# A change to a kernel

A Trainium2 kernel in Tile. Each change is traced through the code before it is run; then its result is given, and at the end why.

## The inputs

From the reference program:

~~~python
D_MODEL = 1024
BATCH = 1
SEQ = 512
DEPTH = 2
HEAD_DIM = 64
N_HEADS_TOTAL = D_MODEL // HEAD_DIM
N_HEADS_A = N_HEADS_TOTAL // 4
N_HEADS_B = N_HEADS_TOTAL // 4
N_HEADS_C = N_HEADS_TOTAL // 2
N_KV_C = N_HEADS_C // 4
N_IDX_HEADS = 4
IDX_DIM = HEAD_DIM
TOPK_MAX = 256
WINDOW = 128
BLOCK = 128
ROPE_THETA = 10000.0
NORM_EPS = 1e-6
MIX_WIDTH = N_HEADS_TOTAL * HEAD_DIM
D_FF = -(-8 * D_MODEL // (3 * 256)) * 256
_COLS = (N_HEADS_A * HEAD_DIM, HEAD_DIM, HEAD_DIM,
         N_IDX_HEADS * IDX_DIM, IDX_DIM, N_IDX_HEADS,
         N_HEADS_B * HEAD_DIM, N_HEADS_B * HEAD_DIM, N_HEADS_B * HEAD_DIM,
         N_HEADS_C * HEAD_DIM, N_KV_C * HEAD_DIM, N_KV_C * HEAD_DIM)
IN_COLS = sum(_COLS)
CHUNK = 64
Q_BLOCK = 128
RMS_EPS = 1e-6
SUBLN_EPS = 1e-5
D_MIX = D_MODEL
D_FF_2 = 4 * D_MODEL
DA_WIDTH = D_MIX // 4
DA_V = 64
DA_HEADS = DA_WIDTH // DA_V
DA_QK = DA_V // 2
MLA_WIDTH = D_MIX // 4
MLA_V = 64
MLA_HEADS = MLA_WIDTH // MLA_V
MLA_NOPE = 64
def setup_inputs(seed=0):
    out = dict(first_inputs(seed))
    for name, value in second_inputs(seed + 1).items():
        if name != "x":
            out[name + "_2"] = value
    return out
def setup_inputs(seed=0):
    import zlib
    import numpy as np
    out = dict(_drawn_inputs(seed))
    spreads = {}
    factors = {'ln1': 3.907,
     'ln2': 6.288,
     'qn_a': 8.0,
     'kn_a': 8.0,
     'qn_c': 8.0,
     'kn_c': 8.0,
     'sinks': 22.199,
     'g_out': 5.52,
     'norm_g_2': 16.191,
     'diff_lambda_2': 8.0,
     'diff_subln_g_2': 200.0,
     'mla_q_norm_g_2': 64.0,
     'mla_kv_norm_g_2': 60.127,
     'conv_b_2': 60.176,
     'ssm_norm_g_2': 64.0,
     'b_ada_2': 3.57,
     'a_log_2': 2.69,
     'd_skip_2': 64.0}
    for name, (base, spread) in spreads.items():
        noise = np.random.default_rng([zlib.crc32(name.encode()), seed]).standard_normal(out[name].shape)
        drawn = base * np.exp(spread * noise) if base else spread * noise
        out[name] = jnp.asarray(drawn.astype(out[name].dtype))
    for name, factor in factors.items():
        out[name] = (out[name] * factor).astype(out[name].dtype)
    return out
~~~

## The kernel

This version passes the check below. Parts that the changes do not touch are left out, as marked.

~~~python
import math
from contextlib import ExitStack
import numpy as np
import concourse.bass as bass
import concourse.tile as tile
from concourse import mybir
from concourse._compat import with_exitstack
F32 = mybir.dt.float32
F32R = mybir.dt.float32r
BF16 = mybir.dt.bfloat16
I32 = mybir.dt.int32
AF = mybir.ActivationFunctionType
ALU = mybir.AluOpType
AX = mybir.AxisListType
P = 128
D = 1024
S = 512
NB = 4
KT = 8
DEPTH = 2
FF1 = 2816
FF2 = 4096
NF1 = FF1 // P
NF2 = FF2 // P
NSEL = 128
BIG = 1.0e30
EPS = 1e-6
A_CHUNKS = (("idx", 324), ("dsa", 384), ("sbv", 512), ("sbqk", 512), ("swq", 512))
B_CHUNKS = (("mla", 424), ("aqk", 512), ("vz", 384), ("zz", 384))
CHUNK1 = 8
CHUNK2 = 8
def _col_layout():
    names = []
    for l in range(DEPTH):
        names += [(f"ln1_{l}", 8), (f"ln2_{l}", 8), (f"bmod_{l}", 48), (f"gout_{l}", 8)]
    for l in range(DEPTH):
        names += [(f"bada_{l}", 48)] + [(f"ng{i}_{l}", 8) for i in range(4)]
        names += [(f"qng_{l}", 2), (f"kvng_{l}", 1), (f"woutg_{l}", 8), (f"convw_{l}", 24), (f"convb_{l}", 6)]
    off, o = {}, 0
    for n, w in names:
        off[n] = (o, w)
        o += w
    return off, o
def _row_layout():
    names = []
    for l in range(DEPTH):
        names += [(f"qna_{l}", 64), (f"kna_{l}", 64), (f"qnc_{l}", 64), (f"knc_{l}", 64), (f"sinks_{l}", 8)]
    for l in range(DEPTH):
        names += [(f"lam_{l}", 128), (f"dtb_{l}", 8), (f"alog_{l}", 8), (f"dskip_{l}", 8)]
    off, o = {}, 0
    for n, w in names:
        off[n] = (o, w)
        o += w
    return off, o
COLS, NCOLS = _col_layout()
ROWS, NROWS = _row_layout()
CONST_W = {"ident": 128, "cm": 512, "swm": 256, "sbm": 128, "tgt": 128, "tle": 128, "cosd": 256, "sins": 256,
           "invf": 16}
def _const_offsets():
    off, o = {}, 0
    for n, w in CONST_W.items():
        off[n] = (o, w)
        o += w
    return off, o
COFF, NCONST = _const_offsets()
# ... lines 66 to 68 left out
    def put(n, a):
        o, w = COFF[n]
        c[:, o:o + w] = a
    put("ident", np.eye(P, dtype=np.float32))
    cm = np.zeros((P, 512), np.float32)
    cm[:, 384:] = np.where(q[None, :] <= q[:, None], 0.0, -BIG)
    put("cm", cm)
    k2 = np.arange(2 * P)
    diff = q[:, None] + P - k2[None, :]
    put("swm", np.where((diff >= 0) & (diff < P), 0.0, -BIG))
    put("sbm", np.where(q[None, :] < q[:, None], 0.0, -BIG))
    put("tgt", (q[:, None] > q[None, :]).astype(np.float32))
    put("tle", (q[:, None] <= q[None, :]).astype(np.float32))
    inv = (1.0 / (np.float32(10000.0) ** (np.arange(0, 64, 2, dtype=np.float32) / np.float32(64)))).astype(np.float32)
    ang = (np.arange(S, dtype=np.float32)[:, None] * inv[None, :]).astype(np.float32)
    cos = np.cos(ang.astype(np.float64)).astype(np.float32).reshape(NB, P, 32)
    sin = np.sin(ang.astype(np.float64)).astype(np.float32).reshape(NB, P, 32)
    put("cosd", np.concatenate([cos, cos], -1).transpose(1, 0, 2).reshape(P, 256))
    put("sins", np.concatenate([-sin, sin], -1).transpose(1, 0, 2).reshape(P, 256))
    inv2 = (1.0 / (np.float32(10000.0) ** (np.arange(0, 32, 2, dtype=np.float32) / np.float32(32)))).astype(np.float32)
    put("invf", np.broadcast_to(inv2, (P, 16)))
    return c
class Net:
    def __init__(self, ctx, tc, io):
        self.tc, self.nc, self.io = tc, tc.nc, io
        ep = ctx.enter_context
        self.cp = ep(tc.tile_pool(name="const", bufs=1))
        self.xp = ep(tc.tile_pool(name="xres", bufs=1))
        self.hp = ep(tc.tile_pool(name="hT", bufs=2))
        self.wp = ep(tc.tile_pool(name="w", bufs=4))
        self.mp = ep(tc.tile_pool(name="mod", bufs=2))
        self.gp = ep(tc.tile_pool(name="grow", bufs=2))
        self.p4 = ep(tc.tile_pool(name="s4", bufs=9))
        self.p2 = ep(tc.tile_pool(name="s2", bufs=17))
        self.sm = ep(tc.tile_pool(name="small", bufs=16))
        self.ps = ep(tc.tile_pool(name="ps", bufs=6, space=bass.MemoryType.PSUM))
        self.po = ep(tc.tile_pool(name="po", bufs=2, space=bass.MemoryType.PSUM))
        self.dp = ep(tc.tile_pool(name="dr", bufs=2, space=bass.MemoryType.DRAM))
        self.uid = 0
        self.bgq = []
        self.setup()
    def nm(self, s):
        self.uid += 1
        return f"{s}_{self.uid}"
    def t4(self, shape=(P, 1024), dt=F32, name="t4"):
        return self.p4.tile(list(shape), dt, tag="s4", name=self.nm(name))
    def t2(self, shape=(P, 512), dt=F32, name="t2"):
        return self.p2.tile(list(shape), dt, tag="s2", name=self.nm(name))
    def tiny(self, shape, dt=F32, name="sm"):
        return self.sm.tile(list(shape), dt, tag="sm", name=self.nm(name))
    def bank(self, name="ps"):
        return self.ps.tile([P, 512], F32, tag="ps", name=self.nm(name))
    def obank(self, name="po"):
        return self.po.tile([P, 512], F32, tag="po", name=self.nm(name))
    def col(self, name):
        o, w = COLS[name]
        return self.cols[:, o:o + w]
    def row(self, name):
        o, w = ROWS[name]
        return self.rows[:, o:o + w]
    def const(self, name):
        o, w = COFF[name]
        return self.consts[:, o:o + w]
    def mm3(self, out, lh, ll, rh, rl, start, stop):
        mm = self.nc.tensor.matmul
        mm(out, lh, rh, start=start, stop=False)
        mm(out, lh, rl, start=False, stop=False)
        mm(out, ll, rh, start=False, stop=stop)
    def power(self, out, in_, p):
        n = in_.shape[-1]
        ex = {-0.5: self.exm}[p]
        self.nc.gpsimd.tensor_tensor(out, in_, ex[:, :n], op=ALU.pow)
    def setup(self):
        nc, io = self.nc, self.io
        self.x = [self.xp.tile([P, D], F32, name=f"x{t}") for t in range(NB)]
        for t in range(NB):
            nc.sync.dma_start(self.x[t], io["x"][t * P:(t + 1) * P, :])
        self.cols = self.cp.tile([P, NCOLS], F32, name="cols")
        nc.sync.dma_start(self.cols, io["cols"])
        self.consts = self.cp.tile([P, NCONST], F32, name="consts")
        nc.sync.dma_start(self.consts, io["consts"])
        self.rows = self.cp.tile([P, NROWS], F32, name="rows")
        r = io["rows"]
        nc.sync.dma_start(self.rows, bass.AP(tensor=r.tensor, offset=r.offset, ap=[[0, P], [1, NROWS]]))
        self.ident = self.const("ident")
        self.identb = self.cp.tile([P, P], BF16, name="identb")
        nc.vector.tensor_copy(self.identb, self.ident)
        self.sbmb = self.cp.tile([P, 4 * P], BF16, name="sbmb")
        nc.vector.tensor_copy(self.sbmb.rearrange("p (h n) -> p h n", n=P),
                              self.const("sbm")[:, None, :].to_broadcast([P, 4, P]))
        self.exm = self.cp.tile([P, 16], F32, name="exm")
        nc.vector.memset(self.exm, -0.5)
        self.modscr = self.cp.tile([P, D], F32, name="modscr")
        self.csil = {}
    def cond(self, blk):
        if blk in self.csil:
            return self.csil[blk]
        nc = self.nc
        c = self.io["c" if blk == 0 else "c2"]
        t = self.cp.tile([P, D], F32, tag="csil", name=self.nm("csil"))
        nc.sync.dma_start(t, bass.AP(tensor=c.tensor, offset=c.offset, ap=[[0, P], [1, D]]))
        nc.scalar.activation(t, t, AF.Silu)
        self.csil[blk] = t
        return t
    def mod_tile(self, lay, f):
        nc = self.nc
        blk = lay // DEPTH
        cs = self.cond(blk)
        m = self.mods[lay]
        w = self.mp.tile([P, D], F32, tag="modw", name=self.nm("modw"))
        nc.sync.dma_start(w, self.io["wmod"][lay, f])
        nc.vector.scalar_tensor_tensor(self.modscr, w, 1.0, cs, op0=ALU.mult, op1=ALU.mult, accum_out=m[:, f:f + 1])
    def mod_group(self, lay, g):
        nc = self.nc
        m = self.mods[lay]
        blk, l = divmod(lay, DEPTH)
        b = self.col(("bmod_%d" if blk == 0 else "bada_%d") % l)[:, g * 8:g * 8 + 8]
        mg = m[:, g * 8:g * 8 + 8]
        nc.vector.tensor_add(mg, mg, b)
        if g in (1, 4):
            gn = {(0, 1): "ln1_%d", (0, 4): "ln2_%d", (1, 1): "ng0_%d", (1, 4): "ng2_%d"}[blk, g] % l
            nc.vector.scalar_tensor_tensor(mg, mg, 1.0, self.col(gn), op0=ALU.add, op1=ALU.mult)
        elif g in (2, 5) and blk == 1:
            nc.vector.tensor_mul(mg, mg, self.col(("ng1_%d" if g == 2 else "ng3_%d") % l))
    def mod_list(self, lay, groups):
        out = []
        for g in groups:
            for i in range(8):
                out.append(lambda f=g * 8 + i: self.mod_tile(lay, f))
                if i == 7:
                    f0 = out.pop()
                    out.append(lambda f0=f0, g=g: (f0(), self.mod_group(lay, g)))
        return out
    def new_mods(self, lay):
        self.mods[lay] = self.cp.tile([P, 48], F32, tag=f"mods{lay % 2}", name=self.nm("mods"))
    def bg(self, n):
        for _ in range(n):
            if self.bgq:
                self.bgq.pop(0)()
    def gate_row(self, lay, g):
        nc = self.nc
        pt = self.bank("gr")
        nc.tensor.transpose(pt[:8, :P], self.mods[lay][:, g * 8:g * 8 + 8], self.ident)
        s = self.t2(name="gr")[:8, :P]
        nc.vector.tensor_copy(s, pt[:8, :P])
        d = self.dp.tile([8, P], F32, tag="gd", name=self.nm("gd"))
        nc.sync.dma_start(d, s)
        r = self.gp.tile([P, D], F32, tag="grow", name=self.nm("grow"))
        nc.sync.dma_start(r, bass.AP(tensor=d.tensor, offset=d.offset, ap=[[0, P], [1, D]]))
        return r
    def unit(self, src, n, gains=None, prio=600):
        nc = self.nc
        with self.tc.high_priority(offset=prio):
            raw = self.wp.tile([P, 1024], F32, tag="raw", name=self.nm("raw"))
            nc.sync.dma_start(raw[:, :n], src[:, :n])
            hi = self.wp.tile([P, 1024], F32R, tag="whi", name=self.nm("whi"))
            lo = self.wp.tile([P, 1024], F32R, tag="wlo", name=self.nm("wlo"))
            if gains is None:
                nc.scalar.copy(hi[:, :n], raw[:, :n])
                nc.vector.tensor_sub(lo[:, :n], raw[:, :n], hi[:, :n].bitcast(F32))
            else:
                w = n // len(gains)
                for i, g in enumerate(gains):
                    a = slice(i * w, (i + 1) * w)
                    nc.scalar.activation(hi[:, a], raw[:, a], AF.Copy, scale=g)
                    nc.vector.scalar_tensor_tensor(lo[:, a], raw[:, a], g, hi[:, a].bitcast(F32),
                                                   op0=ALU.mult, op1=ALU.subtract)
        return hi, lo
    def hl(self):
        h = self.hp.tile([P, NB, KT, P], F32R, tag="hT", name=self.nm("hThi"))
        l = self.hp.tile([P, NB, KT, P], F32R, tag="hT", name=self.nm("hTlo"))
        return h, l
    def norm_T(self, lay, ga, gb):
# ... lines 242 to 244 left out
        for t in range(NB):
            xs = self.t4(name="xs")
            ss = self.tiny([P, 1])
            nc.scalar.activation(xs, self.x[t], AF.Square, accum_out=ss)
            r = self.tiny([P, 1])
            nc.gpsimd.tensor_scalar(r, ss, 1.0 / D, EPS, op0=ALU.mult, op1=ALU.add)
            self.power(r, r, -0.5)
            nc.vector.tensor_scalar_mul(xs, self.x[t], r)
            for h in range(2):
# ... lines 254 to 258 left out
                for k in range(4):
                    kk = h * 4 + k
                    a = m[:, ga * 8 + kk:ga * 8 + kk + 1]
                    b = m[:, gb * 8 + kk:gb * 8 + kk + 1]
                    sl = slice(k * P, (k + 1) * P)
                    if k % 2 == 0:
                        nc.vector.tensor_scalar(v[:, sl], pt[:, sl], a, b, op0=ALU.mult, op1=ALU.add)
                    else:
                        nc.scalar.activation(v[:, sl], pt[:, sl], AF.Identity, scale=a, bias=b)
                hs = hh[:, t, h * 4:h * 4 + 4, :].rearrange("p k n -> p (k n)")
                ls = hlo[:, t, h * 4:h * 4 + 4, :].rearrange("p k n -> p (k n)")
# ... lines 270 to 272 left out
    def proj(self, src, base, ncols, hT, consume, gains=None, bg=0):
        ps = [self.bank("pj") for _ in range(NB)]
        hh, hlo = hT
        for u in range(4):
            wh, wl = self.unit(src[base + u], 2 * ncols, gains=gains and gains[2 * u:2 * u + 2])
            for t in range(NB):
                for i in range(2):
                    k = 2 * u + i
                    self.mm3(ps[t][:, :ncols], hh[:, t, k, :], hlo[:, t, k, :], wh[:, i * ncols:(i + 1) * ncols],
                             wl[:, i * ncols:(i + 1) * ncols], k == 0, k == KT - 1)
            self.bg(bg)
        for t in range(NB):
            consume(t, ps[t])
    def rope(self, src, nh, C, Sn, half, out, eng=None):
        nc = self.nc
        w = 2 * half
        t1 = self.t2(name="rp1")[:, :nh * w].rearrange("p (h d) -> p h d", d=w)
        t2 = self.t2(name="rp2")[:, :nh * w].rearrange("p (h d) -> p h d", d=w)
        nc.vector.tensor_tensor(t1, src, C[:, None, :].to_broadcast([P, nh, w]), op=ALU.mult)
        nc.vector.tensor_tensor(t2[:, :, :half], src[:, :, half:], Sn[:, None, :half].to_broadcast([P, nh, half]),
                                op=ALU.mult)
        nc.vector.tensor_tensor(t2[:, :, half:], src[:, :, :half], Sn[:, None, half:].to_broadcast([P, nh, half]),
                                op=ALU.mult)
        (eng or nc.vector).tensor_tensor(out, t1, t2, op=ALU.add)
    def rstd(self, src, nh, w, out, eps=EPS):
        nc = self.nc
        sq = self.t2(name="sq")
        nc.scalar.activation(sq[:, :nh * w], src, AF.Square)
        nc.vector.tensor_reduce(out, sq[:, :nh * w].rearrange("p (h d) -> p h d", d=w), axis=AX.X, op=ALU.add)
        nc.gpsimd.tensor_scalar(out, out, 1.0 / w, eps, op0=ALU.mult, op1=ALU.add)
        self.power(out, out, -0.5)
    def transposes(self, pairs, bank):
        for i, ap in enumerate(pairs):
            self.nc.tensor.transpose(bank[:, i * P:(i + 1) * P], ap, self.ident)
    def finish(self, o, t, c0, yT, nh=4, sums=None, eps=EPS, gain=1.0, norm=True):
# ... lines 308 to 332 left out
    def put_yT(self, y, n, t, c0, yT):
        nc = self.nc
        yh, yl = yT
        pt = self.bank("yt")
        nk = n // P
        self.transposes([y[:, i * P:(i + 1) * P] for i in range(nk)], pt)
        k0 = c0 // P
        hs = yh[:, t, k0:k0 + nk, :].rearrange("p k n -> p (k n)")
        ls = yl[:, t, k0:k0 + nk, :].rearrange("p k n -> p (k n)")
        nc.scalar.copy(hs, pt[:, :n])
        nc.vector.tensor_sub(ls, pt[:, :n], hs.bitcast(F32))
    def b1_attention(self, lay, hT):
        nc, tc, io = self.nc, self.tc, self.io
# ... lines 346 to 348 left out
        def gained(gname):
            g = self.row(gname)
            tt = self.t2(name="gt")
            Ct = tt[:, 0:256].rearrange("p (t d) -> p t d", d=64)
            St = tt[:, 256:512].rearrange("p (t d) -> p t d", d=64)
            nc.gpsimd.tensor_tensor(Ct, cosd, g[:, None, :].to_broadcast([P, NB, 64]), op=ALU.mult)
            nc.gpsimd.tensor_tensor(St[:, :, :32], sins[:, :, :32], g[:, None, 32:].to_broadcast([P, NB, 32]),
                                    op=ALU.mult)
            nc.gpsimd.tensor_tensor(St[:, :, 32:], sins[:, :, 32:], g[:, None, :32].to_broadcast([P, NB, 32]),
                                    op=ALU.mult)
            return Ct, St
        W = io["win1"]
# ... lines 361 to 364 left out
        def take_idx(t, ps):
            r = self.t2(name="ri")
            src = ps[:, :320].rearrange("p (h d) -> p h d", d=64)
            self.rope(src, 5, cosd[:, t, :], sins[:, t, :], 32, r[:, :320].rearrange("p (h d) -> p h d", d=64))
            nc.vector.tensor_copy(r[:, 320:384], r[:, 256:320])
            nc.vector.tensor_copy(wi[:, t, :], ps[:, 320:324])
            pt = self.bank("it")
            self.transposes([r[:, 0:128], r[:, 128:256], r[:, 256:384]], pt)
            nc.scalar.copy(qiT[:, :, t * P:(t + 1) * P], pt[:, :256].rearrange("p (a n) -> p a n", a=2))
            nc.scalar.copy(kiT[:, t * P:(t + 1) * P], pt[:, 256:384])
# ... lines 375 to 412 left out
        def take_sbqk(t, ps):
            q = self.t2(name="qb")
            nc.scalar.copy(q, ps)
            pt = self.bank("bt")
            self.transposes([q[:, i * P:(i + 1) * P] for i in range(4)], pt)
            nc.scalar.activation(qbT[:, :, t * P:(t + 1) * P], pt[:, :256].rearrange("p (a n) -> p a n", a=2),
                                 AF.Copy, scale=0.125)
            nc.vector.tensor_copy(kbT[:, :, t * P:(t + 1) * P], pt[:, 256:].rearrange("p (a n) -> p a n", a=2))
# ... lines 421 to 424 left out
        def take_swq(t, ps):
            self.rstd(ps, 8, 64, scC[:, t, :])
            nc.gpsimd.tensor_scalar(scC[:, t, :], scC[:, t, :], 0.125, 0.0, op0=ALU.mult, op1=ALU.add)
            q = self.t2(name="qc")
            self.rope(ps.rearrange("p (h d) -> p h d", d=64), 8, Cqc[:, t, :], Sqc[:, t, :], 32,
                      q.rearrange("p (h d) -> p h d", d=64))
            pt = self.bank("ct")
            self.transposes([q[:, i * P:(i + 1) * P] for i in range(4)], pt)
            for i in range(2):
                nc.scalar.copy(qcT[i][:, :, t * P:(t + 1) * P],
                               pt[:, i * 256:(i + 1) * 256].rearrange("p (a n) -> p a n", a=2))
        self.proj(W, base + 16, 512, hT, take_swq, bg=2 if lay == 0 else 0)
        qaT = self.t4((P, 2, S), name="qaT")
        kaT = self.t2((P, S), name="kaT")
        va = self.t2((P, NB, 64), name="va")
        scA = self.tiny([P, NB, 4], name="scA")
        Cqa, Sqa = gained(f"qna_{l}")
        Cka, Ska = gained(f"kna_{l}")
        def take_dsa(t, ps):
            nc.scalar.copy(va[:, t, :], ps[:, 320:384])
            rs = self.tiny([P, 5])
            self.rstd(ps[:, :320], 5, 64, rs)
            nc.gpsimd.tensor_scalar(scA[:, t, :], rs[:, :4], 0.125, 0.0, op0=ALU.mult, op1=ALU.add)
            r = self.t2(name="ra")
            self.rope(ps[:, :256].rearrange("p (h d) -> p h d", d=64), 4, Cqa[:, t, :], Sqa[:, t, :], 32,
                      r[:, :256].rearrange("p (h d) -> p h d", d=64))
            self.rope(ps[:, 256:320].rearrange("p (h d) -> p h d", d=64), 1, Cka[:, t, :], Ska[:, t, :], 32,
                      r[:, 256:320].rearrange("p (h d) -> p h d", d=64))
            nc.vector.tensor_scalar_mul(r[:, 320:384], r[:, 256:320], rs[:, 4:5])
            nc.vector.tensor_scalar_mul(r[:, 256:320], r[:, 256:320], rs[:, 4:5])
            pt = self.bank("at")
            self.transposes([r[:, 0:128], r[:, 128:256], r[:, 256:384]], pt)
            nc.scalar.copy(qaT[:, :, t * P:(t + 1) * P], pt[:, :256].rearrange("p (a n) -> p a n", a=2))
            nc.scalar.copy(kaT[:, t * P:(t + 1) * P], pt[:, 256:384])
        self.proj(W, base + 4, 384, hT, take_dsa, bg=2 if lay == 0 else 0)
        yT = self.hl()
        nc.scalar.preload_act_table_set("natural_log_exp_and_others")
        for t in range(1, NB):
            nk = (t + 1) * P
            s = sc[t]
            m8 = self.tiny([P, 8])
            for _ in range(NSEL // 8):
                nc.vector.max(m8, s[:, :nk])
                nc.vector.match_replace(s[:, :nk], m8, s[:, :nk], -3.0e38)
            nc.vector.tensor_scalar(s[:, :nk], s[:, :nk], -2.0e38, -BIG, op0=ALU.is_gt, op1=ALU.mult)
        for t in range(NB):
            nk = (t + 1) * P
            hb = 2 if t < 2 else 1
            o = self.obank("ob")
            for heads in ([(0, 2), (1, 3)] if hb == 2 else [(0,), (1,), (2,), (3,)]):
                b = self.bank("z")
                nc.tensor.matmul(b[:, :hb * nk].rearrange("p (h n) -> p h n", n=nk)[:, :, nk - P:], self.identb,
                                 self.sbmb[:, :hb * P].rearrange("p (h n) -> p h n", n=P), start=True, stop=True)
                for i, h in enumerate(heads):
                    p0 = 64 * (h % 2)
                    c0 = i * nk
                    nc.tensor.matmul(b[:, c0:c0 + nk], qbT[p0:p0 + 64, h // 2, t * P:(t + 1) * P],
                                     kbT[p0:p0 + 64, h // 2, :nk], start=False, stop=True, skip_group_check=True)
                n = hb * nk
                e = self.t2(name="e")
                nc.scalar.activation(e[:, :n], b[:, :n], AF.Abs)
                nc.scalar.activation(e[:, :n], e[:, :n], AF.Exp, scale=-1.0)
                nc.scalar.activation(e[:, :n], e[:, :n], AF.Ln, bias=1.0)
                rl = self.t2(name="rz")
                nc.scalar.activation(rl[:, :n], b[:, :n], AF.Relu)
                C = self.t2(name="C")
                for i in range(hb):
                    sl = slice(i * nk, (i + 1) * nk)
                    nc.vector.tensor_tensor_scan(C[:, sl][:, ::-1], rl[:, sl][:, ::-1], e[:, sl][:, ::-1], 0.0,
                                                 ALU.add, ALU.add)
                nc.vector.tensor_tensor(C[:, :n], b[:, :n], C[:, :n], op=ALU.subtract)
                nc.scalar.activation(e[:, :n], C[:, :n], AF.Exp)
                self.pv(e, heads, t + 1, lambda h, j: vb[:, j, h * 64:(h + 1) * 64], o)
            self.finish(o[:, :256], t, 256, yT)
        swm = self.const("swm")
        sinks = self.row(f"sinks_{l}")
        for t in range(NB):
# ... lines 502 to 505 left out
            for g in range(2):
# ... lines 507 to 509 left out
                for hh in range(2):
                    b = self.bank("sw")
                    p0 = 64 * hh
                    for i in range(2):
                        nc.tensor.matmul(b[:, i * nk:(i + 1) * nk], qcT[g][p0:p0 + 64, i, t * P:(t + 1) * P],
                                         kcT[p0:p0 + 64, g, k0:k0 + nk], start=True, stop=True)
                    s = self.t2(name="sm")
                    for i in range(2):
                        h = 2 * i + hh
# ... lines 519 to 530 left out
                for hh in range(2):
                    for i in range(2):
                        h = 2 * i + hh
                        sl = slice(i * nk, (i + 1) * nk)
                        nc.scalar.activation(sms[hh][:, sl], sms[hh][:, sl], AF.Exp, scale=scl[:, h:h + 1],
                                             bias=nb_[:, h:h + 1], accum_out=sums[:, h:h + 1])
                    self.pv(sms[hh], (hh, hh + 2), nb,
                            lambda h, j: vc[:, (t - 1 + j) if t else 0, g * 64:(g + 1) * 64], o)
                nc.vector.tensor_add(sums, sums, es)
                self.finish(o[:, :256], t, 512 + 256 * g, yT, sums=sums)
        for t in range(NB):
# ... lines 542 to 547 left out
            for h in range(4):
# ... lines 549 to 557 left out
                nc.scalar.activation(s[:, :nk], s[:, :nk], AF.Exp, scale=scA[:, t, h:h + 1], bias=nb_[:, h:h + 1],
                                     accum_out=sums[:, h:h + 1])
                self.pv(s, (h,), t + 1, lambda h, j: va[:, j, :], o)
            self.finish(o[:, :256], t, 0, yT, sums=sums)
        return yT
    def pv(self, p, heads, nblk, v, o):
        nc = self.nc
        n = len(heads) * nblk
        pt = self.bank("pT")
        self.transposes([p[:, i * P:(i + 1) * P] for i in range(n)], pt)
# ... lines 568 to 570 left out
        else:
            nc.vector.tensor_copy(s[:, :n * P], pt[:, :n * P])
        for i, h in enumerate(heads):
            for j in range(nblk):
                a = (i * nblk + j) * P
                nc.tensor.matmul(o[:, h * 64:(h + 1) * 64], s[:, a:a + P], v(h, j), start=j == 0,
                                 stop=j == nblk - 1)
    def residual_gate(self, lay, t, n, ps, grow, last):
        nc = self.nc
        tmp = self.t2(name="rg")
        sl = slice(n * 512, (n + 1) * 512)
        nc.vector.tensor_tensor(tmp, ps, grow[:, sl], op=ALU.mult)
        (nc.vector if last else nc.gpsimd).tensor_tensor(self.x[t][:, sl], self.x[t][:, sl], tmp, op=ALU.add)
    def b1_layer(self, lay):
        nc, io = self.nc, self.io
        l = lay
        hT = self.norm_T(lay, 1, 0)
        yT = self.b1_attention(lay, hT)
        while lay == 0 and self.bgq:
            self.bg(1)
        g1 = self.gate_row(lay, 2)
        gout = self.col(f"gout_{l}")
        gains = [gout[:, k:k + 1] for k in range(KT)]
        for n in range(2):
            self.proj(io["wo1"], l * 8 + n * 4, 512, yT,
                      lambda t, ps, n=n: self.residual_gate(lay, t, n, ps, g1, True), gains=gains)
        hT = self.norm_T(lay, 4, 3)
        g2 = self.gate_row(lay, 5)
        self.new_mods(lay + 1)
        self.bgq = self.mod_list(lay + 1, [1, 0, 2, 4, 3, 5])
        chunks = [(a, min(a + CHUNK1, NF1)) for a in range(0, NF1, CHUNK1)]
        for ci, (a, b) in enumerate(chunks):
            gT = []
            for f in range(a, b):
                gp, up = self.bank("g"), self.bank("u")
                for j, ps in enumerate((gp, up)):
                    wh, wl = self.unit(io["wgu1"][l, f, j], 1024)
                    self.ff_mm(ps, wh, wl, hT)
                s = self.t2(name="silu")
                nc.scalar.activation(s, gp, AF.Silu)
                nc.vector.tensor_tensor(s, s, up, op=ALU.mult)
                gT.append(self.split_g(s))
                self.bg(2)
            self.down(io["wd1"], l, a, gT,
                      lambda t, n, ps, last=ci == len(chunks) - 1: self.residual_gate(lay, t, n, ps, g2, last))
        while self.bgq:
            self.bg(1)
    def ff_mm(self, ps, wh, wl, hT):
        hh, hlo = hT
        for k in range(KT):
            sl = slice(k * P, (k + 1) * P)
            self.mm3(ps.rearrange("p (t n) -> p t n", t=NB), wh[:, sl], wl[:, sl], hh[:, :, k, :], hlo[:, :, k, :],
                     k == 0, k == KT - 1)
    def split_g(self, s):
        nc = self.nc
        gh = self.t2(dt=F32R, name="gh")
        gl = self.t2(dt=F32R, name="gl")
        nc.scalar.copy(gh, s)
        nc.vector.tensor_sub(gl, s, gh.bitcast(F32))
        return gh, gl
    def down(self, w, l, a, gT, consume):
        nf = len(gT)
        for n in range(2):
            ps = [self.bank("dn") for _ in range(NB)]
            for u in range(0, nf, 2):
                wh, wl = self.unit(w[l, n, (a + u) // 2], 1024)
                for t in range(NB):
                    for i in range(2):
                        gh, gl = gT[u + i]
                        ts = slice(t * P, (t + 1) * P)
                        ws = slice(i * 512, (i + 1) * 512)
                        self.mm3(ps[t], gh[:, ts], gl[:, ts], wh[:, ws], wl[:, ws], u + i == 0, u + i == nf - 1)
            for t in range(NB):
                consume(t, n, ps[t])
    def b2_setup(self):
        nc, cp = self.nc, self.cp
        pi = self.t2((P, NB), I32, name="pos")
        nc.sync.dma_start(pi, self.io["pos"])
# ... lines 649 to 666 left out
        r = self.t2((P, NB, 16), name="ra")
        nc.vector.tensor_scalar(r, ang, lim, -lim, op0=ALU.min, op1=ALU.max)
        self.C2 = cp.tile([P, NB, 32], F32, name="C2")
        self.S2 = cp.tile([P, NB, 32], F32, name="S2")
# ... lines 671 to 673 left out
        nc.vector.scalar_tensor_tensor(r, ang, math.pi / 2, k, op0=ALU.add, op1=ALU.add)
        nc.vector.tensor_scalar(r, r, lim, -lim, op0=ALU.min, op1=ALU.max)
        nc.scalar.activation(self.C2[:, :, :16], r, AF.Sin)
        nc.scalar.copy(self.C2[:, :, 16:], self.C2[:, :, :16])
        self.mrow = cp.tile([P, P], BF16, name="mrow")
        self.mcol = cp.tile([P, 64], BF16, name="mcol")
# ... lines 680 to 682 left out
        self.ones = cp.tile([P, 64], F32, name="ones")
        nc.vector.memset(self.ones, 1.0)
    def softmax_exp(self, b, hb, nk, scale, sums, cols, e):
        nc = self.nc
        mx = self.tiny([P, hb])
        nc.vector.tensor_reduce(mx, b[:, :hb * nk].rearrange("p (h n) -> p h n", n=nk), axis=AX.X, op=ALU.max)
        nc.vector.tensor_scalar_mul(mx, mx, -scale)
        for i in range(hb):
            sl = slice(i * nk, (i + 1) * nk)
            nc.scalar.activation(e[:, sl], b[:, sl], AF.Exp, scale=scale, bias=mx[:, i:i + 1],
                                 accum_out=sums[:, cols[i]:cols[i] + 1])
    def b2_mixer(self, lay, hT):
        nc, io = self.nc, self.io
        l = lay - DEPTH
        W = io["win2"]
# ... lines 698 to 709 left out
        def take_mla(t, ps):
# ... lines 711 to 715 left out
            ss = self.tiny([P, 2])
            nc.scalar.activation(cn[:, :256], ps[:, :256], AF.Square, accum_out=ss[:, 0:1])
            nc.scalar.activation(cn[:, 256:384], ps[:, 256:384], AF.Square, accum_out=ss[:, 1:2])
            nc.gpsimd.tensor_scalar(ss[:, 0:1], ss[:, 0:1], 1.0 / 256, EPS, op0=ALU.mult, op1=ALU.add)
            nc.gpsimd.tensor_scalar(ss[:, 1:2], ss[:, 1:2], 1.0 / 128, EPS, op0=ALU.mult, op1=ALU.add)
# ... lines 721 to 729 left out
            self.transposes([cn[:, i * P:(i + 1) * P] for i in range(3)], pt)
            ch, cl = self.t2(dt=F32R, name="ch"), self.t2(dt=F32R, name="cl")
            nc.scalar.copy(ch[:, :384], pt[:, :384])
            nc.vector.tensor_sub(cl[:, :384], pt[:, :384], ch[:, :384].bitcast(F32))
            qp, kp = self.bank("uq"), self.bank("ukv")
            (qh, ql), (vh, vl) = latw["q"], latw["kv"]
            for k in range(2):
                sl, ws = slice(k * P, (k + 1) * P), slice(k * 384, (k + 1) * 384)
                self.mm3(qp[:, :384], ch[:, sl], cl[:, sl], qh[:, ws], ql[:, ws], k == 0, k == 1)
            self.mm3(kp, ch[:, 256:384], cl[:, 256:384], vh[:, :512], vl[:, :512], True, True)
            qc = self.t2(name="qc")[:, :384].rearrange("p (h d) -> p h d", d=96)
# ... lines 741 to 756 left out
        def take_z(t, ps):
            zs[t] = self.t2(name="zs")
            nc.scalar.activation(zs[t], ps, AF.Silu)
# ... lines 760 to 770 left out
                                               op0=ALU.mult, op1=ALU.add)
            nc.scalar.activation(y, y, AF.Silu, bias=cb[:, c:c + 1])
            xc.append(y)
        bmT, cmT = xc[4], xc[5]
        xt = {}
        btok = self.t2((P, NB, P), name="btok")
        for t in range(NB):
            ts = slice(t * P, (t + 1) * P)
            pt = self.bank("xt")
            self.transposes([xc[c][:, ts] for c in range(4)], pt)
            xt[t] = self.t2(name="xt")
            nc.scalar.copy(xt[t], pt)
        pt = self.bank("bt")
        self.transposes([bmT[:, t * P:(t + 1) * P] for t in range(NB)], pt)
        nc.vector.tensor_copy(btok, pt.rearrange("p (t n) -> p t n", t=NB))
        qdT = self.t4((P, 2, S), name="qdT")
        kdT = self.t4((P, 2, S), name="kdT")
        vd = self.t4((P, NB, 256), name="vd")
        def take_aqk(t, ps):
            q = self.t2(name="aq")
            nc.scalar.copy(q, ps)
            pt = self.bank("aT")
            self.transposes([q[:, i * P:(i + 1) * P] for i in range(4)], pt)
            nc.scalar.copy(qdT[:, :, t * P:(t + 1) * P], pt[:, :256].rearrange("p (a n) -> p a n", a=2))
            nc.vector.tensor_copy(kdT[:, :, t * P:(t + 1) * P], pt[:, 256:].rearrange("p (a n) -> p a n", a=2))
        self.proj(W, base + 8, 512, hT, take_aqk)
        self.proj(W, base + 12, 256, hT, lambda t, ps: nc.scalar.copy(vd[:, t, :], ps[:, :256]))
        yT = self.hl()
        nc.scalar.preload_act_table_set("natural_log_exp_and_others")
        dt = self.tiny([P, NB, 8], name="dt")
        sg = self.tiny([P, NB, 8], name="dtx")
        nc.scalar.activation(sg, dtr, AF.Abs)
        nc.scalar.activation(sg, sg, AF.Exp, scale=-1.0)
        nc.scalar.activation(sg, sg, AF.Ln, bias=1.0)
        nc.vector.scalar_tensor_tensor(dt, dtr, 0.0, sg, op0=ALU.max, op1=ALU.add)
        na = self.tiny([P, 8], name="na")
        nc.scalar.activation(na, self.row(f"alog_{l}"), AF.Exp)
        dtA = self.tiny([P, NB, 8], name="dtA")
        nc.vector.scalar_tensor_tensor(dtA, dt, -1.0, na[:, None, :].to_broadcast([P, NB, 8]), op0=ALU.mult,
                                       op1=ALU.mult)
        tgt, tle = self.const("tgt"), self.const("tle")
        dsk = self.row(f"dskip_{l}")
        st = None
        for t in range(NB):
            ts = slice(t * P, (t + 1) * P)
            pe = self.bank("cs")
            nc.tensor.matmul(pe[:, 0:8], tle, dtA[:, t, :], start=True, stop=True)
            nc.tensor.matmul(pe[:, 8:16], tgt, dtA[:, t, :], start=True, stop=True)
            nc.tensor.matmul(pe[:64, 16:20], self.ones, dtA[:, t, 0:4], start=True, stop=True)
            nc.tensor.matmul(pe[64:, 16:20], self.ones, dtA[:, t, 4:8], start=True, stop=True)
            ex = self.tiny([P, 20], name="ex")
            nc.scalar.activation(ex, pe[:, :20], AF.Exp)
            xd = self.t2(name="xd")
            xt3 = xt[t].rearrange("p (h d) -> p h d", d=64)
            xd3 = xd.rearrange("p (h d) -> p h d", d=64)
            nc.vector.tensor_tensor(xd3, xt3, dt[:, t, :, None].to_broadcast([P, 8, 64]), op=ALU.mult)
            yd = self.obank("yd")
            yo = [self.bank("yo"), self.bank("yo")] if t else None
# ... lines 829 to 880 left out
            for g in range(2):
                nc.scalar.activation(jk[:, :256], y[:, g * 256:g * 256 + 256], AF.Square, accum_out=ss[:, g:g + 1])
            nc.gpsimd.tensor_scalar(ss, ss, 1.0 / 256, EPS, op0=ALU.mult, op1=ALU.add)
            self.power(ss, ss, -0.5)
# ... lines 885 to 887 left out
        for t in range(NB):
# ... lines 889 to 892 left out
            for h0 in range(0, 4, hb):
                b = self.bank("ms")
                heads = list(range(h0, h0 + hb))
                nc.tensor.matmul(b[:, :hb * nk].rearrange("p (h n) -> p h n", n=nk)[:, :, nk - 64:],
                                 self.mrow[0:1, :], self.mcol[0:1, None, :].to_broadcast([1, hb, 64]), start=True,
                                 stop=True)
                for i, h in enumerate(heads):
                    nc.tensor.matmul(b[:, i * nk:(i + 1) * nk], qmT[h // 2][:96, h % 2, t * P:(t + 1) * P],
                                     kmT[h // 2][:96, h % 2, :nk], start=False, stop=True, skip_group_check=True)
                e = self.t2(name="em")
                self.softmax_exp(b, hb, nk, 96.0 ** -0.5, sums, heads, e)
                self.pv(e, heads, t + 1, lambda h, j: vm[:, j, h * 64:(h + 1) * 64], o)
            self.finish(o[:, :256], t, 256, yT, sums=sums, norm=False)
        lp = self.row(f"lam_{l}")
        lam = self.tiny([P, 2], name="lam")
        lj = self.tiny([P, 32], name="lj")
        for i in range(2):
            nc.vector.scalar_tensor_tensor(lj, lp[:, 64 * i:64 * i + 32], 1.0, lp[:, 64 * i + 32:64 * i + 64],
                                           op0=ALU.mult, op1=ALU.mult, accum_out=lam[:, i:i + 1])
        nc.scalar.activation(lam, lam, AF.Exp)
        nlam = self.tiny([P, 1], name="nlam")
        nc.vector.scalar_tensor_tensor(nlam, lam[:, 1:2], -li, lam[:, 0:1], op0=ALU.add, op1=ALU.subtract)
        for t in range(NB):
# ... lines 916 to 918 left out
            for h in range(4):
# ... lines 920 to 935 left out
                nc.vector.scalar_tensor_tensor(es[0][:, :nk], es[1][:, :nk], c, es[0][:, :nk], op0=ALU.mult,
                                               op1=ALU.add)
                self.pv(es[0], (h,), t + 1, lambda h, j: vd[:, j, h * 64:(h + 1) * 64], o)
            self.finish(o[:, :256], t, 0, yT, sums=sums[:, :4], eps=1e-5, gain=1.0 - li)
        return yT
    def post(self, t, y, grow):
        nc = self.nc
        ss = self.tiny([P, 1])
        jk = self.t4(name="jk")
        nc.scalar.activation(jk, y, AF.Square, accum_out=ss)
        nc.gpsimd.tensor_scalar(ss, ss, 1.0 / D, EPS, op0=ALU.mult, op1=ALU.add)
        self.power(ss, ss, -0.5)
        nc.vector.scalar_tensor_tensor(y, y, ss, grow, op0=ALU.mult, op1=ALU.mult)
        nc.vector.tensor_add(self.x[t], self.x[t], y)
    def b2_layer(self, lay):
        nc, io = self.nc, self.io
        l = lay - DEPTH
        if lay == DEPTH:
            self.b2_setup()
        hT = self.norm_T(lay, 1, 0)
        yT = self.b2_mixer(lay, hT)
        g1 = self.gate_row(lay, 2)
        wg = self.col(f"woutg_{l}")
        gains = [wg[:, k:k + 1] for k in range(KT)]
        yb = [None] * NB
        def take_out(t, ps, n):
            if n == 0:
                yb[t] = self.t4(name="yb")
            nc.scalar.copy(yb[t][:, n * 512:(n + 1) * 512], ps)
            if n == 1:
                self.post(t, yb[t], g1)
        for n in range(2):
            self.proj(io["wo2"], l * 8 + n * 4, 512, yT, lambda t, ps, n=n: take_out(t, ps, n), gains=gains)
        hT = self.norm_T(lay, 4, 3)
        g2 = self.gate_row(lay, 5)
        if lay + 1 < 2 * DEPTH:
            self.new_mods(lay + 1)
            self.bgq = self.mod_list(lay + 1, [1, 0, 2, 4, 3, 5])
        ya = [None] * NB
        nch = NF2 // CHUNK2
        def take_down(t, n, ps, ci):
            sl = slice(n * 512, (n + 1) * 512)
            if ci == 0:
                if n == 0:
                    ya[t] = self.t4(name="ya")
                nc.scalar.copy(ya[t][:, sl], ps)
            else:
                nc.vector.tensor_add(ya[t][:, sl], ya[t][:, sl], ps)
            if ci == nch - 1 and n == 1:
                self.post(t, ya[t], g2)
        for ci in range(nch):
            gT = []
            for f in range(ci * CHUNK2, (ci + 1) * CHUNK2):
                up = self.bank("u")
                wh, wl = self.unit(io["wu2"][l, f], 1024)
                self.ff_mm(up, wh, wl, hT)
                s = self.t2(name="rl")
                nc.scalar.activation(s, up, AF.Relu)
                nc.vector.tensor_mul(s, s, s)
                gT.append(self.split_g(s))
                self.bg(2)
            self.down(io["wd2"], l, ci * CHUNK2, gT, lambda t, n, ps, ci=ci: take_down(t, n, ps, ci))
        while self.bgq:
            self.bg(1)
    def run(self, nlayers=4):
        nc = self.nc
        self.mods = {}
        self.new_mods(0)
        for f in self.mod_list(0, [1, 0]):
            f()
        self.bgq = self.mod_list(0, [2, 4, 3, 5])
        for lay in range(nlayers):
            if lay < 2:
                self.b1_layer(lay)
            else:
                self.b2_layer(lay)
        for t in range(NB):
            nc.sync.dma_start(self.io["out"][t * P:(t + 1) * P, :], self.x[t])
@with_exitstack
def net_kernel(ctx: ExitStack, tc: tile.TileContext, io, nlayers=4):
    Net(ctx, tc, io).run(nlayers)
def _units_cols(w, sizes, kk=2):
    out = []
    for c0, nc_ in sizes:
        blk = w[:, c0:c0 + nc_].reshape(KT // kk, kk, P, nc_).transpose(0, 2, 1, 3).reshape(KT // kk, P, kk * nc_)
        out.append(blk)
    return out
def _prep(inp):
    f = np.float32
    g = {k: np.asarray(v) for k, v in inp.items()}
# ... lines 1026 to 1032 left out
    def putc(n, a):
        o, w = COLS[n]
        cols[:, o:o + w] = a
    def pc(v):
        return np.asarray(v).reshape(-1, P).T
    rows = np.zeros((1, NROWS), f)
    def putr(n, a):
        o, w = ROWS[n]
        rows[0, o:o + w] = np.asarray(a).reshape(-1)
# ... lines 1042 to 1071 left out
    def pad_units(units):
        out = np.zeros((len(units), P, 1024), f)
        for i, u in enumerate(units):
            out[i, :, :u.shape[1]] = u
        return out
    units = []
    for l in range(DEPTH):
# ... lines 1079 to 1081 left out
        for parts in ((qi, ki, wi), (qa, ka, va), (vb, kc, vc), (qb, kb), (qc,)):
            cc = np.concatenate(parts, 1)
            units += list(_units_cols(cc, [(0, cc.shape[1])])[0])
    arr["win1"] = pad_units(units)
    def halves(w):
        k = w.shape[0] // P
        return w.reshape(k // 2, 2, P, 2, 512).transpose(3, 0, 2, 1, 4).reshape(2, k // 2, P, 1024)
    arr["wo1"] = np.concatenate([halves(g["w_o"][l]).reshape(8, P, 1024) for l in range(DEPTH)])
    arr["wd1"] = np.stack([halves(g["w_down"][l]) for l in range(DEPTH)])
    def ftiles(w):
        n = w.shape[1] // P
        return w.reshape(KT, P, n, P).transpose(2, 1, 0, 3).reshape(n, P, 1024)
    u2 = []
    for l in range(DEPTH):
        w = g["w_in_2"][l]
        aq, ak, av, cq, ckv, kr, z, xbc, dt = np.split(
            w, np.cumsum([256, 256, 256, 256, 128, 32, 512, 768])[:8], axis=1)
        for parts in ((cq, ckv, kr, dt), (z,), (aq, ak), (av,)):
            cc = np.concatenate(parts, 1)
            u2 += list(_units_cols(cc, [(0, cc.shape[1])])[0])
    arr["win2"] = pad_units(u2)
    arr["wxbc"] = np.stack([ftiles(g["w_in_2"][l][:, 1696:2464]) for l in range(DEPTH)])
# ... lines 1104 to 1107 left out
    arr["wu2"] = np.stack([ftiles(g["w_up_2"][l]) for l in range(DEPTH)])
    arr["wd2"] = np.stack([halves(g["w_down_2"][l]) for l in range(DEPTH)])
    arr["wgu1"] = np.stack([np.stack([ftiles(g["w_gate"][l]), ftiles(g["w_up"][l])], 1) for l in range(DEPTH)])
    return arr
def _build(arrays, nlayers=4):
    import concourse.bacc as _bacc
    nc = _bacc.Bacc("TRN2", target_bir_lowering=False, num_devices=1)
    io = {}
    for n, a in arrays.items():
        io[n] = nc.dram_tensor(f"in_{n}_dram", a.shape, mybir.dt.from_np(a.dtype), kind="ExternalInput").ap()
    io["out"] = nc.dram_tensor("out_0_dram", (S, D), F32, kind="ExternalOutput").ap()
    with tile.TileContext(nc) as tc:
        net_kernel(tc, io, nlayers)
    return nc
def kernel(**inputs):
    from concourse.bass_utils import run_bass_kernel_spmd as _run
    arrays = _prep(inputs)
    nc = _build(arrays)
    r = _run(nc, [{f"in_{n}_dram": a for n, a in arrays.items()}], core_ids=[0])
    return r.results[0]["out_0_dram"].reshape(1, S, D)
~~~

## The check

Each version is built for the chip and then run in the instruction-level simulator with its race detector on. The run must end, and the outputs must be finite and agree with the reference within bounds. A version can fail by a data race, a semaphore race, a deadlock, NaN or inf, wrong values, a read of memory that it has not written, or a refusal by the build. The simulator fills memory that was never written with NaN and refuses most reads of bytes that still belong to an earlier tile. Tile gives a tile its slot at its first write; tiles of one tag take their slots in the order in which the code first writes them, while other ready work may be reordered; a deadlock over slots is found when the kernel is built. The race detector takes semaphore waits and drains, with what follows from them, as order. Queue order serves between TensorE's matmuls and transposes, except in the row-tile case below; on another engine it does not order a compute instruction's write after an earlier compute instruction's read, whatever the distance. It also counts as data races, when nothing orders them, two engines on one PSUM bank and 32-partition quadrant, reads included; two matmuls from different row tiles of one tiling mode into one bank and quadrant; and two Pool instructions in which different Q7 cores both read or both write the same 16 partitions, the cores being counted from each operand's start partition. A wait on an engine's compute instruction covers its earlier compute instructions. Most reads of SBUF or PSUM bytes last written under another tensor's name are refused, padding included.

## Change 1, to the kernel above

~~~diff
--- before.py
+++ after.py
@@ -99,8 +99,9 @@
         self.mp = ep(tc.tile_pool(name="mod", bufs=2))
         self.gp = ep(tc.tile_pool(name="grow", bufs=2))
         self.p4 = ep(tc.tile_pool(name="s4", bufs=9))
-        self.p2 = ep(tc.tile_pool(name="s2", bufs=17))
-        self.sm = ep(tc.tile_pool(name="small", bufs=16))
+        self.p2 = ep(tc.tile_pool(name="s2", bufs=16))
+        self.sm = ep(tc.tile_pool(name="small", bufs=64))
+        self.sl = ep(tc.tile_pool(name="smallw", bufs=8))
         self.ps = ep(tc.tile_pool(name="ps", bufs=6, space=bass.MemoryType.PSUM))
         self.po = ep(tc.tile_pool(name="po", bufs=2, space=bass.MemoryType.PSUM))
         self.dp = ep(tc.tile_pool(name="dr", bufs=2, space=bass.MemoryType.DRAM))
@@ -115,7 +116,11 @@
     def t2(self, shape=(P, 512), dt=F32, name="t2"):
         return self.p2.tile(list(shape), dt, tag="s2", name=self.nm(name))
     def tiny(self, shape, dt=F32, name="sm"):
+        if int(np.prod(shape[1:])) > 8:
+            return self.sl.tile(list(shape), dt, tag="sl", name=self.nm(name))
         return self.sm.tile(list(shape), dt, tag="sm", name=self.nm(name))
+    def act_set(self, name):
+        self.tc.keep_in_program_order(self.nc.scalar.preload_act_table_set(name))
     def bank(self, name="ps"):
         return self.ps.tile([P, 512], F32, tag="ps", name=self.nm(name))
     def obank(self, name="po"):
@@ -458,7 +463,7 @@
             nc.scalar.copy(kaT[:, t * P:(t + 1) * P], pt[:, 256:384])
         self.proj(W, base + 4, 384, hT, take_dsa, bg=2 if lay == 0 else 0)
         yT = self.hl()
-        nc.scalar.preload_act_table_set("natural_log_exp_and_others")
+        self.act_set("natural_log_exp_and_others")
         for t in range(1, NB):
             nk = (t + 1) * P
             s = sc[t]
@@ -796,7 +801,7 @@
         self.proj(W, base + 8, 512, hT, take_aqk)
         self.proj(W, base + 12, 256, hT, lambda t, ps: nc.scalar.copy(vd[:, t, :], ps[:, :256]))
         yT = self.hl()
-        nc.scalar.preload_act_table_set("natural_log_exp_and_others")
+        self.act_set("natural_log_exp_and_others")
         dt = self.tiny([P, NB, 8], name="dt")
         sg = self.tiny([P, NB, 8], name="dtx")
         nc.scalar.activation(sg, dtr, AF.Abs)
~~~

### Trace

1. The diff, hunk by hunk.
   - Pools: tag `s2` goes from 17 to 16 slots, tag `sm` from 16 to 64, and a new pool `smallw` has tag `sl` with 8 slots.
   - `tiny`: tiles with more than 8 elements per partition go to `sl`, the rest stay in `sm`. A new method `act_set` wraps the table preload in `self.tc.keep_in_program_order(...)`.
   - `b1_attention`: the preload before the top-k loop goes through `act_set`.
   - `b2_mixer`: the preload before `dt` goes through `act_set`.

2. Space. An `s2` slot is `[P, 512]` F32, 2048 bytes per partition, so one slot fewer saves 2048 bytes. The old `sm` slot was sized by `[P, NB, 8]`, 32 floats or 128 bytes, times 16 = 2048 bytes. The new `sm` slot holds at most 8 floats, 32 bytes, times 64 = 2048 bytes. The `sl` pool takes 128 × 8 = 1024 bytes. The net is about 1 KiB less, unless padding of the small slots enlarges them; nothing printed points to a shortage.

3. The routing in `tiny`. `int(np.prod(shape[1:]))` gives 1 for `[P, 1]`, 8 for `m8`, 5 for `rs`, and `hb` for `mx`; these stay in `sm`. It gives 16 for `scA`, 20 for `ex`, and 32 for `dt`, `sg`, `dtA` and `lj`; these go to `sl`. `np` is imported. Each tile is still written before it is read under its own name, because only the pool differs.

4. Can the 8 `sl` slots jam? In `b2_mixer`, `dt` and `dtA` stay live over the state loop, `sg` ends at the write of `dt`, and `ex` lives for one trip. The printed tiles are `dt`, `sg`, `dtA`, one or two `ex`, and later `lj`. With `dtr`, whose creation is left out, the number held together stays under 8. In `b1_attention`, `scA` and `scC` are held through the attention. The count closes for the printed tiles; the allocations on left-out lines cannot be counted.

5. Do the preloads move wrongly? `act_set` still issues the same `nc.scalar.preload_act_table_set(name)` with the same set name and passes its result to `keep_in_program_order`. The printed code does not show that method's body, so its effect is taken as its name says. The set holds both exp and ln, as the Trainium skill's page "ScalarE: Activation LUTs" lists, which matches the Exp and Ln that follow. An ordering constraint on this instruction changes no bytes. No fault can be derived from printed lines here.

6. The `s2` count, taken at its heaviest point: the feed-forward of `b1_layer`. `NF1 = 2816 // 128 = 22` and `CHUNK1 = 8`, so the chunks are (0, 8), (8, 16) and (16, 22). Each trip of `for f in range(a, b)` does:
   - `s = self.t2(name="silu")`, written by the Silu activation, then multiplied in place by `up`;
   - `gT.append(self.split_g(s))`, where `split_g` makes `gh = self.t2(dt=F32R, name="gh")` and `gl = self.t2(dt=F32R, name="gl")`, writes `gh` by `nc.scalar.copy(gh, s)`, and writes `gl` by `nc.vector.tensor_sub(gl, s, gh.bitcast(F32))`.
   All three carry tag `s2`, and the `gh`, `gl` pairs are kept in `gT` until `down` has read them.

7. Trips by hand, first chunk.
   - f = 0: `s`, `gh`, `gl` take 3 slots; after the subtract `s` is released and 2 remain.
   - f = 3: 6 held on entry, 9 at the subtract, 8 after.
   - f = 6: 12 held, 15 at the subtract, 14 after.
   - f = 7: 14 held. `s` makes 15 and `gh` makes 16. `gl` needs a 17th slot at its first write, which is the subtract itself.
   The old pool had exactly 17. The new one has 16.

8. Question: can one of the 16 holders be released before that subtract? `s` is read by the subtract, so it is held until the subtract has run. The new `gh` is read by the subtract as well and by `down` later. The other 14 are the pairs of f = 0 to 6, whose releases depend on every accessor, and the accessors are the matmuls of `down`.

9. Could `down` run early enough to free the pair of f = 0? `down` makes two passes, `for n in range(2)`, and each reads every pair: `gh, gl = gT[u + i]`. The release of `gT[0]` therefore needs its matmuls in the pass n = 1, for all four `t`. Those write four banks from `ps = [self.bank("dn") for _ in range(NB)]`. Pass n = 0 already holds four banks, and tag `ps` has 6 slots. At most two banks remain for n = 1, so its t = 2 and t = 3 matmuls need banks from pass n = 0.

10. Could pass n = 0 give up its banks? A bank is released after `consume(t, n, ps[t])`, which reads the finished sum. The sum ends with `u + i == nf - 1`, that is `gT[7]`, whose `gl` is the tile waiting for a slot. In addition, `residual_gate` makes `tmp = self.t2(name="rg")`, an `s2` tile that the code first writes after `gl`, so it cannot overtake. The cycle is: `gl` of f = 7 waits for a slot; a slot waits for pass n = 1; pass n = 1 waits for banks of pass n = 0; pass n = 0 waits for `gl` of f = 7. Reordering of ready work cannot break it, because every edge is data or a slot.

11. Do background tasks free anything? `self.bg(2)` runs `mod_tile` and `mod_group`, which use the `modw`, `modscr` and `mods` tiles and no `s2` tile. They neither take nor return a slot of that tag.

12. The other chunk loop, briefly. `b2_layer` has `CHUNK2 = 8`, one `s` named "rl" and the same `split_g`, so it also reaches 14 + 3 = 17 at the eighth trip. The same shortage stands there. The last chunk of `b1_layer` has 6 trips and peaks at 10 + 3 = 13, which is under 16.

13. Weighing. The small-tile split changes no value in the printed lines, and the preload wrapper shows no fault there, though its builder method is not visible. The slot shortage is met in layer 0's first feed-forward chunk, on every schedule, since 17 tiles must be live at one subtract with 16 slots. A deadlock over slots is found when the kernel is built, so no run, race or value question should be reached. The forecast is a deadlock at build.

Verdict before the run: it deadlocks (chance of passing: 3 in 100).

### Result

The version deadlocked.

~~~text
DeadlockException: Deadlock detected!
Tile gl_812_3767 (needed by I-3769, InstTensorTensor from kernel.py::634) is waiting for a slot of tag 's2' of pool 's2' (bufs=16); all of that tag's slots are held by gh_720_3239, gh_733_3314, gh_746_3389, gh_759_3464, gh_772_3541, gh_785_3616, gh_798_3691, gh_811_3766, gl_721_3240, gl_734_3315, gl_747_3390, gl_760_3465, gl_773_3542, gl_786_3617, gl_799_3692, silu_810_3763.
Tile whi_849_4009 (needed by I-4011, InstTensorCopy from kernel.py::232) is waiting for a slot of tag 'whi' of pool 'w' (bufs=4); all of that tag's slots are held by whi_829_3873, whi_840_3919, whi_843_3949, whi_846_3979.
Tile raw_873_4156 (needed by I-4157, InstDMACopy from kernel.py::228) is waiting for a slot of tag 'raw' of pool 'w' (bufs=4); all of that tag's slots are held by raw_848_4007, raw_857_4051, raw_860_4081, raw_870_4126.
Tile dn_837_3915 (needed by I-3935, InstMatmult from kernel.py::139) is waiting for a slot of tag 'ps' of pool 'ps' (bufs=6); all of that tag's slots are held by dn_815_3777, dn_816_3778, dn_817_3779, dn_818_3780, dn_835_3913, dn_836_3914.
Tile modw_2879_13864 (needed by I-13865, InstDMACopy from kernel.py::184) is waiting for a slot of tag 'modw' of pool 'mod' (bufs=2); all of that tag's slots are held by modw_2870_13820, modw_2871_13823.
Tile mods_2862_13781 (needed by I-13822, InstTensorScalarPtr from kernel.py::185) is waiting for a slot of tag 'mods1' of pool 'const' (bufs=1); all of that tag's slots are held by mods_710_3173.
If the tiles on a line above must be live at the same time, raise bufs= for their tag or give some of them another tag.
  line 1130, in kernel: nc = _build(arrays)
  line 1124, in _build: with tile.TileContext(nc) as tc:
~~~

## Trying a fix

Steps 6 to 10 found this fault: `gl_812` waits at line 634 while eight `gh`, seven `gl` and `silu_810` hold all 16 `s2` slots. Restoring 17 also leaves `rg` one beside 16 operands; reusing `silu` would not. `sm` at 32 pays for it.

~~~diff
--- before.py
+++ after.py
@@ -100,6 +100,6 @@
         self.gp = ep(tc.tile_pool(name="grow", bufs=2))
         self.p4 = ep(tc.tile_pool(name="s4", bufs=9))
-        self.p2 = ep(tc.tile_pool(name="s2", bufs=16))
-        self.sm = ep(tc.tile_pool(name="small", bufs=64))
+        self.p2 = ep(tc.tile_pool(name="s2", bufs=17))
+        self.sm = ep(tc.tile_pool(name="small", bufs=32))
         self.sl = ep(tc.tile_pool(name="smallw", bufs=8))
         self.ps = ep(tc.tile_pool(name="ps", bufs=6, space=bass.MemoryType.PSUM))
~~~

Seventeen slots admit the eighth `gl`. Space is tight: the printed pools come to about 207 KiB per partition, so 64 `sm` slots might no longer fit. With 32 × 32 bytes in `sm` and 8 × 128 in `sl`, the small pools return to the old 2048 bytes. `sm` keeps twice its old slots for fewer tiles. The remaining risk is a left-out user of `sl`, or an ordering effect of `act_set` that the deadlock hid; both look minor. Chance of passing: 88 in 100.

The patched version passed the check.

The run confirms that 17 `s2` slots let the build finish, with 8 `sl` slots and `act_set` kept; the patched version was not run on a chip. It cures the fault for the check, at the eighth trip in `b2_layer` too. It gives up the smaller `s2` and two thirds of the widening of `sm`: 16 slots are added instead of 48. No run tried 17 with `sm` at 64, so the need for that cut is not proven.

## Why change 1 failed

When all `bufs` slots of a tag are held, the next tile's first write can go ahead only if some holder can be released without that write. The rule comes from the code's counts and from the message's last advice. Before the change, `bufs=17` fitted the peak of the feed-forward exactly, with no slot to spare; nothing else protected these lines.

On a chip. The build stops while the instructions are being ordered, so no program exists and nothing reaches a chip.

The trace in hindsight. Step 7 decided it with its count, and steps 8 to 10 closed the cycle; those steps hold. The patched version passes with the second place of step 12 unchanged, so 17 slots serve there as well. Step 4 rested partly on left-out allocations and step 5 on an unseen builder method. The patched version keeps `smallw` at 8 slots and both calls of `act_set`, and it passes, so neither doubt turned into a fault for the check.

To carry over. When a change lowers `bufs` of a tag shared by tiles collected in a list over a loop, count the kept tiles plus the temporaries at the last trip's final first write, and check whether their reader can finish without that write.
